# A change to a kernel

A Trainium2 kernel in raw Bass. Each change is traced through the code before it is run; then its result is given, and at the end why.

## The inputs

From the reference program:

~~~python
D_MODEL = 1024
BATCH = 1
SEQ = 256
DEPTH = 1
DEC_BATCH = 8
DEC_SEQ = 4
PAST_LEN = 256
PAGE_SIZE = 128
HEAD_DIM = 64
DSA_GROUPS = ((128, 1), (512, 4), (2048, 16))
DSA_HEADS = 4
DSA_BLOCK = 128
MOBA_HEADS = 4
MOBA_BLOCK = 256
MOBA_TOPK = 3
MOBA_Q_CHUNK = 64
ROT_DIM = HEAD_DIM // 4
ROPE_THETA = 500000.0
D_FF = -(-8 * D_MODEL // (3 * 256)) * 256
N_DSA_GROUPS = len(DSA_GROUPS)
DSA_WIDTH = N_DSA_GROUPS * DSA_HEADS * HEAD_DIM
DSA_OUT = DSA_HEADS * HEAD_DIM
MOBA_WIDTH = MOBA_HEADS * HEAD_DIM
W_IN_SPLITS = [DSA_WIDTH, 2 * DSA_WIDTH, 3 * DSA_WIDTH, 3 * DSA_WIDTH + MOBA_WIDTH,
               3 * DSA_WIDTH + 2 * MOBA_WIDTH, 3 * DSA_WIDTH + 3 * MOBA_WIDTH,
               3 * DSA_WIDTH + 3 * MOBA_WIDTH + D_MODEL]
W_IN_COLS = 3 * DSA_WIDTH + 3 * MOBA_WIDTH + 2 * D_MODEL
LN_EPS = 1e-5
ALPHA = (2 * DEPTH) ** 0.25
BETA = (8 * DEPTH) ** -0.25
kernel_name = "dilated_moba_gated_deepnorm_decoder_step"
_drawn_inputs = setup_inputs
def setup_inputs(seed: int = 0) -> dict:
    key = jax.random.key(seed)
    ks = jax.random.split(key, 24)
    f32 = jnp.float32
    nrm = lambda k, shape, s: jax.random.normal(k, shape, f32) * s
    n_pages = PAST_LEN // PAGE_SIZE
    n_used = DEC_BATCH * n_pages
    n_phys = n_used + max(1, n_used // 4)
    page_table = jax.random.permutation(ks[0], n_phys)[:n_used].reshape(DEC_BATCH, n_pages).astype(jnp.int32)
    lw = [min(w, PAST_LEN) for w, _ in DSA_GROUPS]
    return {
        'x_prompt': nrm(ks[1], (BATCH, SEQ, D_MODEL), 1.0),
        'x_sample': nrm(ks[2], (DEC_BATCH, DEC_SEQ, D_MODEL), 1.0),
        'cache_kv_a0': nrm(ks[3], (DEPTH, DEC_BATCH, lw[0], 2, DSA_HEADS, HEAD_DIM), 1.0),
        'cache_kv_a1': nrm(ks[4], (DEPTH, DEC_BATCH, lw[1], 2, DSA_HEADS, HEAD_DIM), 1.0),
        'cache_kv_a2': nrm(ks[5], (DEPTH, DEC_BATCH, lw[2], 2, DSA_HEADS, HEAD_DIM), 1.0),
        'cache_kv_b': nrm(ks[6], (DEPTH, n_phys, PAGE_SIZE, 2, MOBA_HEADS, HEAD_DIM), 1.0),
        'page_table': page_table,
        'c_prompt': nrm(ks[7], (BATCH, D_MODEL), 1.0),
        'c_sample': nrm(ks[8], (DEC_BATCH, D_MODEL), 1.0),
        'w_ada': nrm(ks[9], (DEPTH, D_MODEL, 6 * D_MODEL), 0.5 * D_MODEL ** -0.5),
        'b_ada': nrm(ks[10], (DEPTH, 6 * D_MODEL), 0.02),
        'w_in': nrm(ks[11], (DEPTH, D_MODEL, W_IN_COLS), D_MODEL ** -0.5),
        'w_pa': nrm(ks[12], (DEPTH, DSA_OUT, D_MODEL), DSA_OUT ** -0.5),
        'w_pb': nrm(ks[13], (DEPTH, MOBA_WIDTH, D_MODEL), MOBA_WIDTH ** -0.5),
        'w_o': nrm(ks[14], (DEPTH, D_MODEL, D_MODEL), BETA * D_MODEL ** -0.5),
        'ln1_g': 1.0 + nrm(ks[15], (DEPTH, D_MODEL), 0.02),
        'ln1_b': nrm(ks[16], (DEPTH, D_MODEL), 0.02),
        'w_up': nrm(ks[17], (DEPTH, D_MODEL, 2 * D_FF), D_MODEL ** -0.5),
        'w_down': nrm(ks[18], (DEPTH, D_FF, D_MODEL), BETA * D_FF ** -0.5),
        'ln2_g': 1.0 + nrm(ks[19], (DEPTH, D_MODEL), 0.02),
        'ln2_b': nrm(ks[20], (DEPTH, D_MODEL), 0.02),
    }
def setup_inputs(seed=0):
    import zlib
    import numpy as np
    out = dict(_drawn_inputs(seed))
    spreads = {}
    factors = {'cache_kv_b': 6.395, 'ln1_g': 7.707, 'ln1_b': 7.771, 'ln2_g': 8.014, 'ln2_b': 8.339}
    for name, (base, spread) in spreads.items():
        noise = np.random.default_rng([zlib.crc32(name.encode()), seed]).standard_normal(out[name].shape)
        drawn = base * np.exp(spread * noise) if base else spread * noise
        out[name] = __import__('jax').numpy.asarray(drawn.astype(out[name].dtype))
    for name, factor in factors.items():
        out[name] = (out[name] * factor).astype(out[name].dtype)
    return out
~~~

## The kernel

This version passes the check below. Parts that the changes do not touch are left out, as marked.

~~~python
import math
from contextlib import ExitStack
import concourse.bass as bass
from concourse import mybir
from concourse.alu_op_type import AluOpType as ALU
F32 = mybir.dt.float32
F32R = mybir.dt.float32r
ACT = mybir.ActivationFunctionType
D = 1024
KT = D // 128
PROMPT = 256
DEC_B, DEC_T = 8, 4
SAMPLE = DEC_B * DEC_T
TOK = PROMPT + SAMPLE
# ... lines 15 to 45 left out
def ropetables():
    import numpy as np
    inv = np.exp(np.float32(-math.log(THETA)) * np.arange(0, ROT, 2, dtype=np.float32) / np.float32(ROT)).astype(np.float32)
    pos = np.concatenate([np.arange(PROMPT), np.tile(PAST + np.arange(DEC_T), DEC_B)]).astype(np.float32)
# ... lines 50 to 58 left out
def prompt_mask(tile, group):
# ... lines 60 to 62 left out
    off = q - k
    ok = off >= 0
    if group < 3:
        ok = ok & (off <= WIN[group]) & (off % DIL[group] == 0)
# ... lines 67 to 69 left out
def sample_mask():
# ... lines 71 to 73 left out
    new_b, new_t = np.arange(SAMPLE) // DEC_T, np.arange(SAMPLE) % DEC_T
# ... lines 75 to 86 left out
C_ID, C_ONE, C_ADA = 0, 128, 256
# ... lines 88 to 96 left out
C_W32 = C_SEL + SAMPLE
C_GM = C_W32 + 32
C_END = C_GM + 2
def constants():
# ... lines 101 to 120 left out
    c[:, C_SEL:C_SEL + SAMPLE] = (b * DEC_T + t)[:, None] == np.arange(SAMPLE)[None, :]
# ... lines 122 to 151 left out
class Count:
    def __init__(self, sem):
        self.sem, self.n = sem, 0
    def up(self, ins):
        ins.then_inc(self.sem, 1)
        self.n = self.n + 1
# ... lines 158 to 194 left out
def build(nc, x_prompt, x_sample, cache_a, cache_rows, cache_b, page_table, c_prompt, c_sample, w_ada, b_ada, w_in,
# ... lines 196 to 208 left out
    xT, _ = sb("xT", [128, KT, TOK])
# ... lines 210 to 223 left out
    mod, _ = sb("mod", [128, 48, 9])
# ... lines 225 to 236 left out
    newk, _ = sb("newk", [128, 2, 4, SAMPLE], F32, o_kT + 2 * 704 * 4)
    assert 2 * 704 + 2 * 4 * SAMPLE <= 1664
# ... lines 239 to 258 left out
    rstd, _ = sb("rstd", [128, TOK], F32, o_tmp + 4 * TOK * 4)
# ... lines 260 to 268 left out
    off_mean, _ = sb("off_mean", [128, TOK], F32, o_tmp + TOK * 4)
    off_sq, _ = sb("off_sq", [128, TOK], F32, o_tmp + 2 * TOK * 4)
    h2_t, _ = sb("h2_t", [128, KT, TOK], F32, o_qkvg + 16 * TOK * 4)
# ... lines 272 to 278 left out
    ident = cst[:, C_ID:C_ID + 128]
    ones = cst[:, C_ONE:C_ONE + 128]
    assert at[0] <= nc.sbuf_usable_end
    psum = nc.alloc_psum_tensor("psum", [128, 8, 512], F32)
    def sem(name):
        return nc.alloc_semaphore(name)
# ... lines 285 to 290 left out
    hi_ready, lo_ready, half_used = sem("hi_ready"), sem("lo_ready"), sem("half_used")
# ... lines 292 to 302 left out
    qz_zero, qz_ready = sem("qz_zero"), sem("qz_ready")
    tok_turned, v_tok, k_tok = sem("tok_turned"), sem("v_tok"), sem("k_tok")
    kt_turned, kt_x, kt_y, scored_s = sem("kt_turned"), sem("kt_x"), sem("kt_y"), sem("scored_s")
    max_s, exp_s, prob_s = sem("max_s"), sem("exp_s"), sem("prob_s")
    probT_turned, probT_s, pv_s, own_added = sem("probT_turned"), sem("probT_s"), sem("pv_s"), sem("own_added")
    scored, maxed, exped, turned, prbT_a, prbT_b, pv_done, o_ready = (sem(n) for n in (
        "scored", "maxed", "exped", "turned", "prbT_a", "prbT_b", "pv_done", "o_ready"))
    oT_turned, oT_h, oT_l = sem("oT_turned"), sem("oT_h"), sem("oT_l")
    gate_ready = sem("gate_ready")
    pab_done, gated_ready, merged, merged_late, merged_hi, merged_lo = (sem(n) for n in (
        "pab_done", "gated_ready", "merged", "merged_late", "merged_hi", "merged_lo"))
    z_ready, shift_done, shift_ready, shifted, squared = (sem(n) for n in (
# ... lines 315 to 321 stand in the diff
    silu_ready, f_ready, f_hi_ready, f_lo_ready = sem("silu_ready"), sem("f_ready"), sem("f_hi_ready"), sem("f_lo_ready")
    down_done, z2_ready, z2_turned = sem("down_done"), sem("z2_ready"), sem("z2_turned")
    masks_in, new_keys = sem("masks_in"), sem("new_keys")
    half_bank = sem("half_bank")
    z2_seen, gain_split, gain_ready, diag_ready, cleared = (sem(n) for n in ("z2_seen", "gain_split", "gain_ready", "diag_ready", "cleared"))
    var2, std2, rs2, stat_ready, stat_turned, stat_kept = (sem(n) for n in ("var2", "std2", "rs2", "stat_ready", "stat_turned", "stat_kept"))
    y_full, y_done, y_done_act = sem("y_full"), sem("y_done"), sem("y_done_act")
    dve_link = Count(sem("dve_link"))
    sp_past = sem("sp_past")
    def raw_need(n, slot):
        extra = sum(1 for m in (PAB0, PAB0 + 1) if m % RAW == slot and n >= m)
        return 16 * (n // RAW + 1 + extra)
# ... lines 334 to 374 left out
    def split_hi(act, nb, slot4, rslot, hh, need, by_rows=False):
# ... lines 376 to 378 left out
        nc.scalar.activation(part(w_hi, slot4, by_rows), raw_half(rslot, hh, by_rows), ACT.Copy).then_inc(hi_ready, 1)
    def split_lo(dve, nb, slot4, rslot, hh, by_rows=False):
        dve.wait_ge(hi_ready, nb + 1)
        nc.vector.tensor_tensor(part(w_lo, slot4, by_rows), raw_half(rslot, hh, by_rows),
                                part(w_hi, slot4, by_rows).bitcast(F32), ALU.subtract).then_inc(lo_ready, 1)
# ... lines 384 to 404 left out
    SHIFT_BLOCKS = 2
    SHIFT_ORDER = (4, 5, 6, 7, 0, 1, 2, 3)
    SUM_ORDER = (4, 0, 1, 2, 3, 5, 6, 7)
    IN_QUARTERS = 6
    GAINED_BANK = ((4, 5, 6), (3, 7, 0))
    STAT_BANK = 1
    def z2_at(t, q):
        if q < 2:
            return 4 + t, 256 * q
        return (2 * q + 3 + t // 2) % 8, 256 * (t % 2)
    def down_bank(hcol, m):
# ... lines 416 to 421 stand in the diff
    @block.sync
    def _(sp):
        sp.dma_start(ctok[0:1, :], c_prompt).then_inc(c_in, 16)
        sp.dma_start(ctok[1:9, :], c_sample).then_inc(c_in, 16)
        def free_slot(n):
            m = n - RAW
            if m >= 0 and ada_chunk(m) is not None:
                sp.wait_ge(ada_used, N_ADA0 + N_ADA_MIX + N_ADA_LATE + N_ADA_BEFORE[m] + 1)
            elif m >= 0:
                sp.wait_ge(lo_ready, FIRST_HALF[m + 1])
        def load(n, slot, src, dst):
# ... lines 433 to 454 left out
        sp.dma_start(x_tok[0:SAMPLE, 2, :], x_sample.rearrange("b t d -> (b t) d")).then_inc(xs_in, 16)
# ... lines 456 to 467 left out
        sp.dma_start(pages[:], page_table.rearrange("b n -> (b n)").unsqueeze(0)).then_inc(pages_in, 16)
# ... lines 469 to 586 left out
        for t in range(3):
            nt = 128 if t < 2 else SAMPLE
# ... lines 589 to 596 left out
    def mm3(out, hi_l, lo_l, hi_r, lo_r, start, stop):
        nc.tensor.matmul(out, hi_l, hi_r, start=start, stop=False, skip_group_check=True)
        nc.tensor.matmul(out, hi_l, lo_r, start=False, stop=False, skip_group_check=True)
        return nc.tensor.matmul(out, lo_l, hi_r, start=False, stop=stop, skip_group_check=True)
    def unit_mm(pe, nb, slot, bank, rhs_ready=None, before=0):
        pe.wait_ge(lo_ready, nb + 1)
        wh, wl = part(w_hi, slot, False), part(w_lo, slot, False)
        for k in range(KT):
            if rhs_ready is not None:
                pe.wait_ge(rhs_ready, before + k + 1)
            mm = mm3(psum[:, bank, 0:TOK], wh[:, k, :], wl[:, k, :], act_hi[:, k, :], act_lo[:, k, :], k == 0, k == KT - 1)
        mm.then_inc(half_used, 1)
    def ada_mm(pe, q, src, arrived, need):
# ... lines 610 to 613 left out
        for kk in range(4):
            mm = nc.tensor.matmul(psum[32 * kk:32 * kk + 32, ADA_BANK[i], :], c_z[:, 4 * a + kk, :], src[:, kk, :],
                                  start=(a == 0), stop=(a == 1), skip_group_check=True)
        mm.then_inc(ada_used, 1)
    def ada_first(pe, q):
# ... lines 619 to 622 left out
        for kk in range(KT):
            mm = nc.tensor.matmul(psum[32 * (kk % 4):32 * (kk % 4) + 32, ADA_BANK[i], 256 * a:256 * a + 256], c_z[:, kk, :],
                                  src[:, 256 * kk:256 * kk + 256], start=(kk < 4), stop=(kk >= 4), skip_group_check=True)
# ... lines 626 to 630 left out
    def ada_turn(pe, i):
        pe.wait_ge(ada_row, i + 1)
        for hh in range(4):
            mm = nc.tensor.transpose(psum[:, ADA_BANK[i], 128 * hh:128 * hh + 128], rowbuf[:, i % 2, 128 * hh:128 * hh + 128], ident)
# ... lines 635 to 650 left out
    def _(pe):
        def keep_warm(n):
            for _ in range(n):
                nc.tensor.matmul(psum[:, 5, 0:256], ident, cst[:, 0:256], start=True, stop=True, skip_group_check=True)
# ... lines 655 to 659 left out
        keep_warm(3)
        pe.wait_ge(rows_in, 48)
        nc.tensor.transpose(psum[:, 1, 0:64], rows[:, :], cst[0:64, 0:64]).then_inc(turned_rows, 1)
        def turn_x():
            pe.wait_ge(x_in, 16)
            for t in range(2):
                for k in range(KT):
                    mm = nc.tensor.transpose(psum[:, 1 + 2 * t + k // 4, 128 * (k % 4):128 * (k % 4) + 128],
                                             x_tok[:, t, 128 * k:128 * k + 128], ident)
# ... lines 669 to 671 left out
            for k in range(KT):
                mm = nc.tensor.transpose(psum[:, 0, SAMPLE * k:SAMPLE * k + SAMPLE],
                                         x_tok[0:SAMPLE, 2, 128 * k:128 * k + 128], cst[0:SAMPLE, 0:SAMPLE])
# ... lines 675 to 677 left out
        keep_warm(4)
# ... lines 679 to 681 left out
        keep_warm(1)
        ada_turn(pe, 0)
        ada_first(pe, 2)
        keep_warm(1)
# ... lines 686 to 712 left out
        for j in range(8):
# ... lines 714 to 719 left out
            for kind in range(2):
                bank = 2 * (1 - j % 2) + kind
# ... lines 722 to 733 left out
                for t in range(2):
                    nc.tensor.transpose(psum[:, bank, 128 * t:128 * t + 128], qkvg[:, blk, 128 * t:128 * t + 128], ident)
                nc.tensor.transpose(psum[0:SAMPLE, bank, 256:384], qkvg[:, blk, PROMPT:TOK], ident).then_inc(tok_turned, 1)
        pe.wait_ge(ada_mod, 10)
        def keys_turn(i):
# ... lines 739 to 746 left out
            for n, (tile, nr, _) in enumerate(kv_pieces()):
                bank = 4 + 2 * (q % 2) + (n >= 3)
                col = 128 * n if n < 3 else (0, 64, 192)[n - 3]
                mm = nc.tensor.transpose(psum[:, bank, col:col + nr], kv_tiles(b, 0, tile)[0:nr, 0, 128 * hp:128 * hp + 128],
                                         cst[0:nr, 0:nr])
            mm.then_inc(kt_turned, 1)
        def sample_scores(quad):
# ... lines 754 to 760 left out
            for g, (c0, n, bank, o0) in enumerate(KEY_COLS):
                for q in range(4):
                    mm = nc.tensor.matmul(psum[32 * q:32 * q + 32, bank, o0:o0 + n], qz[:, g, hp, q, 16 * half:16 * half + 32],
                                          keys_at(q)[:, c0:c0 + n], start=(quad == 0 and g in (0, 2)), stop=(quad == 3),
                                          skip_group_check=True)
            mm.then_inc(scored_s, 1)
        def new_scores():
            pe.wait_ge(new_keys, 24)
            for g, (bank, o0) in enumerate(NEW_AT):
                for hp in range(2):
                    nc.tensor.matmul(psum[:, bank, o0:o0 + SAMPLE], q_rows[:, g, hp, :], newk[:, hp, g, :], start=False, stop=(hp == 1),
                                     skip_group_check=True)
# ... lines 773 to 782 left out
        def sample_probs_turn():
            pe.wait_ge(prob_s, 2)
            for n, (c0, nc_) in enumerate(S_PIECES):
                mm = nc.tensor.transpose(psum[0:nc_, 5 + n // 4, 128 * (n % 4):128 * (n % 4) + 128],
                                         s_prb[:, c0:c0 + nc_], ident)
                if n in (3, 7, 9):
                    mm.then_inc(probT_turned, 1)
        def sample_new():
            pe.wait_ge(masked_s, 1)
            for g in range(4):
                mm = nc.tensor.matmul(psum[:, 7, 256 * (g // 3):256 * (g // 3) + 256], s_prbT[0:SAMPLE, 6 + g, :],
                                      tok[0:SAMPLE, 2, 1, 256 * g:256 * g + 256], start=(g == 0), stop=(g >= 2),
                                      skip_group_check=True)
            mm.then_inc(pv_s, 1)
        def sample_values(half):
# ... lines 798 to 802 left out
            for n, (tile, nr, br) in enumerate(((0, 128, 0), (1, 128, 0), (2, 128, 0), (5, 64, 0), (3, 128, 1), (4, 128, 1))):
                for q in range(4):
                    mm = nc.tensor.matmul(psum[32 * q:32 * q + 32, 7, 256 * br:256 * br + 256],
                                          s_prbT[0:nr, n, 32 * q:32 * q + 32], kv_tiles(4 * half + q, 1, tile)[0:nr, 0, :],
                                          start=(n == 0), stop=(n in (3, 5)), skip_group_check=True)
            mm.then_inc(pv_s, 1)
        def score(u, i, n):
# ... lines 810 to 812 left out
            return nc.tensor.matmul(psum[:, 2 + c0 // 512, c0 % 512:c0 % 512 + nk],
                                    qkvg[p0:p0 + E, q_blk(g, h // 2), 128 * t:128 * t + 128],
                                    qkvg[p0:p0 + E, k_blk(g, h // 2), 0:nk], start=True, stop=True, skip_group_check=True)
# ... lines 816 to 835 left out
        def prompt_turn(u):
# ... lines 837 to 842 left out
            for n in range(cols_of(u) // 128):
                mm = nc.tensor.transpose(psum[:, turn_banks(u)[n // 4], 128 * (n % 4):128 * (n % 4) + 128],
                                         prb[:, u % 2, 128 * n:128 * n + 128], ident)
            mm.then_inc(turned, 1)
        def prompt_values(u):
# ... lines 848 to 853 left out
            for i, h in enumerate(heads):
                for g in groups:
                    for kb in range(t + 1):
                        mm = nc.tensor.matmul(psum[:, 6, E * i:E * i + E], prbT[:, u % 2, 128 * n:128 * n + 128],
                                              tok[:, kb, 1, 256 * g + E * h:256 * g + E * h + E],
                                              start=(g == groups[0] and kb == 0), stop=(g == groups[-1] and kb == t),
                                              skip_group_check=True)
                        n += 1
            mm.then_inc(pv_done, 1)
        def outputs_turn(br):
            for f in range(2):
                for t in range(2):
                    mm = nc.tensor.transpose(psum[:, 3 - br, 256 * f + 128 * t:256 * f + 128 * t + 128],
                                             o_tokens[:, t, br, 128 * f:128 * f + 128], ident)
            mm.then_inc(oT_turned, 1)
        for s in range(1, 16):
# ... lines 870 to 874 left out
                sample_probs_turn()
            elif scores_of(s):
                prompt_scores(scores_of(s))
            if 3 <= s < N_UNITS + 3:
                prompt_turn(s - 3)
            if 4 <= s < N_UNITS + 4:
                prompt_values(s - 4)
            if s in (8, 13):
                sample_values(s // 13)
            if s == 11:
                sample_new()
            if s == 14:
# ... lines 887 to 892 stand in the diff
                                  cst[:, C_SEL:C_SEL + SAMPLE], start=(f == 0), stop=True, skip_group_check=True)
        mm.then_inc(sel_done, 1)
        pe.wait_ge(o_ready, N_UNITS)
        outputs_turn(1)
        for h in range(4):
            nb = H_PAB + h
            pe.wait_ge(lo_ready, nb + 1)
            if h == 0:
                pe.wait_ge(oT_l, 2)
            if h == 1:
                pe.wait_ge(oT_l, 3)
            wh, wl = w_hi[:, nb % SPLIT, :], w_lo[:, nb % SPLIT, :]
# ... lines 905 to 915 left out
        def ones_mm(bank, src, m, first, last):
            return nc.tensor.matmul(psum[:, bank, 0:TOK], ones, src[:, m, :], start=first, stop=last)
        def sums(n):
            m = SUM_ORDER[n]
            pe.wait_ge(squared, n + 1)
            ones_mm(3, xT, m, False, n == KT - 1)
# ... lines 922 to 924 left out
        def quarter_sums(first, last):
            pe.wait_ge(squared, last)
            for bank, src in ((4, xT), (5, qkvg[:, 8:16, :])):
                for q in range(last - first):
                    mm = nc.tensor.matmul(psum[32 * q:32 * q + 32, bank, 0:TOK], cst[:, C_W32:C_W32 + 32], src[:, SUM_ORDER[first + q], :],
                                          start=(first == 0), stop=(first > 0), skip_group_check=True)
# ... lines 931 to 951 left out
        for m in range(2, KT):
# ... lines 953 to 955 left out
            if m == SHIFT_BLOCKS:
                for k in range(SHIFT_BLOCKS):
                    pe.wait_ge(z_ready, k + 1)
                    mm = ones_mm(2, xT, k, k == 0, k == SHIFT_BLOCKS - 1)
                mm.then_inc(shift_done, 1)
            if m == 6:
                quarter_sums(0, 4)
                quarter_sums(4, IN_QUARTERS)
        gather_quarters()
        sums(6)
        sums(7)
        ada_start(pe, 20)
        ada_start(pe, 21)
# ... lines 969 to 975 stand in the diff
            for k in range(KT):
                pe.wait_ge(h2_lo, H2_LO_AT[k])
                for q in range(3):
                    wh, wl = (part(w, (H_UP + q) % SPLIT, False) for w in (w_hi, w_lo))
                    mm = mm3(psum[:, UP_BANK[q], 0:TOK], wh[:, k, :], wl[:, k, :], act_hi[:, k, :], act_lo[:, k, :], k == 0, k == KT - 1)
                    if k == KT - 1:
                        mm.then_inc(half_used, 1)
            unit_mm(pe, H_UP + 3, (H_UP + 3) % SPLIT, UP_BANK[3])
        def up_pair(j, second=False):
            for q in range(4):
                nb = j * 4 + (H_UP + q)
# ... lines 987 to 1001 left out
        def z2_turn(m):
            pe.wait_ge(z2_ready, max(m + 1, 4))
            for t in range(3):
                nt = 128 if t < 2 else SAMPLE
                bank, c0 = z2_at(t, m // 2)
                c = c0 + 128 * (m % 2)
                nc.tensor.transpose(psum[0:nt, bank, c:c + 128],
                                    xT[:, m, 128 * t:128 * t + nt], ident).then_inc(z2_turned, 1)
        def z2_gain(t, half):
            nt = 128 if t < 2 else SAMPLE
            for m in range(4 * half, 4 * half + 4):
                c = 128 * (m % 4)
                nc.tensor.matmul(psum[0:nt, GAINED_BANK[half][t], c:c + 128], xT[:, m, 128 * t:128 * t + nt], diag[:, m, :],
                                 start=(m % 4 == 0), stop=False, skip_group_check=True)
        def stats_turn():
            pe.wait_ge(stat_ready, 1)
            nc.tensor.transpose(psum[0:96, STAT_BANK, 0:128], stat_cols[:].rearrange("p t c -> p (t c)").bitcast(F32), ident).then_inc(stat_turned, 1)
            pe.wait_ge(stat_kept, 1)
        def y_sums(t):
            for half in range(2):
                nc.tensor.matmul(psum[:, GAINED_BANK[half][t], :], stat_rows[32 * t:32 * t + 6, :],
                                 gain_rows[32 * t:32 * t + 6, 512 * half:512 * half + 512],
                                 start=False, stop=True, skip_group_check=True).then_inc(y_full, 1)
# ... lines 1025 to 1070 left out
    def _(act):
# ... lines 1072 to 1078 left out
        def ada_rows(i):
            act.wait_ge(ada_used, 2 * i + 2)
            nc.scalar.activation(rowbuf[:, i % 2, :], psum[:, ADA_BANK[i], :], ACT.Copy).then_inc(ada_row, 1)
        def h_leading(k):
            act.wait_ge(h_ready, k + 1)
            nc.scalar.activation(act_hi[:, k, :], qkvg[:, k, :], ACT.Copy).then_inc(h_hi, 1)
        for j in range(2):
            act.wait_ge(turned_x, j + 1)
            nc.scalar.activation(xT[:, 4 * j:4 * j + 4, 0:128], psum[:, 1 + j, :].rearrange("p (k c) -> p k c", c=128),
                                 ACT.Copy).then_inc(x_ready_act, 1)
# ... lines 1089 to 1099 left out
        for q in (0, 2, 4):
            act.wait_ge(first_done, q + 1)
            nc.scalar.activation(qkvg[:, FIRST_BLK + q, :], psum[:, q, 0:TOK], ACT.Copy).then_inc(acc_free[0] if q == 0 else v_free, 1)
        hi_static(act, 10)
        hi_static(act, 11)
        for m, c in enumerate(MIX_C):
            for hh in range(2):
# ... lines 1107 to 1109 left out
                if c in ROPED:
                    act.wait_ge(half_used, nb + 1)
                    nc.scalar.activation(qkvg[:, 2 * c + hh, :], psum[:, hh, 0:TOK], ACT.Copy).then_inc(evicted, 1)
                if nb + AHEAD < H_GATE + 2:
                    hi_static(act, nb + AHEAD)
        for j in range(8):
            act.wait_ge(tok_turned, 2 * j + 1)
            bank = 2 * (1 - j % 2)
            nc.scalar.activation(tok[:, 0:2, 1, 128 * j:128 * j + 128],
                                 psum[:, bank, 0:256].rearrange("p (t c) -> p t c", t=2), ACT.Copy)
            nc.scalar.activation(tok[0:SAMPLE, 2, 1, 128 * j:128 * j + 128], psum[0:SAMPLE, bank, 256:384],
                                 ACT.Copy).then_inc(v_tok, 1)
        def gate_copy(g):
# ... lines 1123 to 1125 left out
            nc.scalar.activation(qkvg[:, gate_slot(g), :], psum[:, g % 2, 0:TOK], ACT.Copy).then_inc(acc_free[g % 2], 1)
        for i in range(16):
# ... lines 1128 to 1130 left out
            nc.scalar.activation(keys_at(i % 4)[:, 0:384], psum[:, 4 + 2 * (i % 2), 0:384], ACT.Copy).then_inc(kt_x, 1)
# ... lines 1132 to 1137 left out
        for br, (c0, c1) in enumerate(((0, 544), (544, 832))):
            act.wait_ge(max_s, br + 1)
            nc.scalar.activation(s_prb[:, c0:c1], s_msk[:, c0:c1], ACT.Exp, bias=small[:, 4 + br:5 + br], scale=SCALE,
                                 accum_out=small[:, 6 + br:7 + br]).then_inc(exp_s, 1)
        def softmax_exp(u):
# ... lines 1143 to 1146 left out
            for i in range(len(UNITS[u][2])):
                r, n = rows_before(u) + i, keys_of(u)
                act.wait_ge(maxed, r + 1)
                nc.scalar.activation(prb[:, u % 2, i * n:i * n + n], msk[:, i * n:i * n + n], ACT.Exp,
                                     bias=small[:, 16 + r:17 + r], scale=SCALE, accum_out=small[:, 32 + r:33 + r]).then_inc(exped, 1)
        def prbT_copy(u):
# ... lines 1153 to 1156 left out
            nc.scalar.activation(prbT[:, u % 2, 0:n], psum[:, turn_banks(u)[0], 0:n], ACT.Copy).then_inc(prbT_a, 1)
# ... lines 1158 to 1160 left out
        for s in range(1, 16):
# ... lines 1162 to 1164 left out
            if s == 2:
                for n0, n1, rows_n, turned_n in ((0, 3, 128, 1), (3, 4, 64, 1), (4, 6, 128, 2), (6, 8, SAMPLE, 2), (8, 10, SAMPLE, 3)):
# ... lines 1167 to 1169 left out
                    ins = nc.scalar.activation(s_prbT[0:rows_n, n0:n1, :], src, ACT.Copy)
# ... lines 1171 to 1179 left out
        def oT_leading(br):
            act.wait_ge(oT_turned, br + 1)
            nc.scalar.activation(oT_hi[:, 2 * br:2 * br + 2, 0:PROMPT], psum[:, 3 - br, :].rearrange("p (k c) -> p k c", c=PROMPT),
                                 ACT.Copy).then_inc(oT_h, 1)
        oT_leading(0)
        act.wait_ge(sel_done, 1)
        nc.scalar.activation(oT_hi[:, :, PROMPT:TOK], psum[:, 7, 0:4 * SAMPLE].rearrange("p (k c) -> p k c", c=SAMPLE),
                             ACT.Copy).then_inc(oT_h, 1)
# ... lines 1188 to 1192 left out
        def merged_leading(m):
# ... lines 1194 to 1197 left out
            nc.scalar.activation(act_hi[:, m, :], qkvg[:, m, :], ACT.Copy).then_inc(merged_hi, 1)
# ... lines 1199 to 1206 left out
        def square(m, ready, value):
            act.wait_ge(ready, value)
            nc.scalar.activation(qkvg[:, 8 + m, :], xT[:, m, :], ACT.Square).then_inc(squared, 1)
        for m in range(KT):
            if m < AHEAD:
                hi_static(act, H_WO + m + AHEAD)
            if m == SHIFT_BLOCKS:
                act.wait_ge(shift_done, 1)
                nc.scalar.activation(shift[:], psum[:, 2, 0:TOK], ACT.Copy, scale=float(KT // SHIFT_BLOCKS)).then_inc(shift_ready, 1)
# ... lines 1216 to 1220 left out
                square(2, shifted, 7)
                square(3, shifted, 8)
                square(5, z_ready, 6)
            if m == 7:
                act.wait_ge(quarters_done, 2)
                nc.scalar.activation(part_sum[:, 0, :], psum[:, 4, 0:TOK], ACT.Copy).then_inc(quarters_x, 1)
                hi_static(act, H_UP + 3)
            if m >= 6:
                square(m, z_ready, m + 1)
            if 4 <= m < 7:
                hi_static(act, H_UP + m - 4)
# ... lines 1232 to 1238 stand in the diff
        ada_rows(11)
        def h2_leading(m):
            act.wait_ge(h2_ready, m + 1)
            nc.scalar.activation(act_hi[:, m, 0:PROMPT], h2_t[:, m, 0:PROMPT], ACT.Identity,
                                 bias=mod[:, 24 + m, 0:1]).then_inc(h2_hi, 1)
        def h2_sample_leading(part_n, k0, k1):
            act.wait_ge(h2s_ready, part_n)
            nc.scalar.activation(act_hi[:, k0:k1, PROMPT:TOK], h2_t[:, k0:k1, PROMPT:TOK], ACT.Copy).then_inc(h2_hi, 1)
        h2_leading(0)
        h2_sample_leading(1, 0, 2)
        h2_leading(1)
# ... lines 1250 to 1253 left out
        def up_pair(j, k, i):
            for q in range(4):
                nb = j * 4 + (H_UP + q)
                if q < 2:
                    act.wait_ge(half_used, nb + 1)
                    if not isinstance(j, int) or j >= 1:
                        act.wait_ge(f_ready, j * 2 + (q - 1))
                    nc.scalar.activation(silu_t[:, q, :], psum[:, q, 0:TOK], ACT.Silu).then_inc(silu_ready, 1)
                if isinstance(j, int):
                    hi_static(act, nb + AHEAD)
                else:
                    n2 = UP0 + 2 * k + 2 + q // 2
                    split_hi(act, nb + AHEAD, (H_UP + q) % SPLIT, n2 % RAW, q % 2, (i * 2 + raw_need(n2, n2 % RAW) // 16) * 16)
                if q >= 2:
# ... lines 1268 to 1273 stand in the diff
                for m in range(KT):
                    act.wait_ge(x1_scaled, m + 1)
                    nc.scalar.activation(xT[:, m, :], xT[:, m, :], ACT.Identity, bias=lnp[:, 72 + m:73 + m],
                                         scale=lnp[:, 64 + m:65 + m]).then_inc(x1_ready, 1)
        with act.Fori(1, UP_TRIPS) as i:
            for k in range(UP_PAIRS):
                up_pair(i * 3 + k, k, i)
        for j in range(UP_PAIRS * UP_TRIPS, PAIRS):
            up_pair(j, 0, 0)
        for nb in range(H_DOWN, LAST + 1):
            if nb == H_DOWN + 5:
                act.wait_ge(ln_rows_in, 16 * 7)
                nc.scalar.activation(gain_hi[:], gain_raw[:], ACT.Copy).then_inc(gain_split, 1)
            hi_static(act, nb + AHEAD)
        nc.scalar.activation(small[:, 70:71], cst[:, C_EPS:C_EPS + 1], ACT.Sqrt)
        for t in range(3):
            nt = 128 if t < 2 else SAMPLE
# ... lines 1291 to 1294 left out
        nc.scalar.activation(stat_rows[:], psum[0:96, STAT_BANK, 0:128], ACT.Copy).then_inc(stat_kept, 1)
        act.wait_ge(rs2, 2)
        for t in range(3):
            nt = 128 if t < 2 else SAMPLE
            act.wait_ge(y_full, 2 * t + 1)
            nc.scalar.activation(y_tok[0:nt, t, 0:512], psum[0:nt, GAINED_BANK[0][t], :], ACT.Copy,
                                 scale=small[0:nt, 60 + t:61 + t]).then_inc(y_done_act, 1)
    @block.vector
    def _(dve):
        V = nc.vector
        def link(ins):
            dve_link.up(ins)
            dve.wait_ge(dve_link.sem, dve_link.n)
# ... lines 1308 to 1313 left out
        def ada_add(i):
# ... lines 1315 to 1318 left out
            link(V.tensor_reduce(summed, by_group, mybir.AxisListType.X, ALU.add))
            if i < 4:
                V.tensor_tensor(mod[:, 0:16, :].rearrange("p (s m) c -> p s m c", s=2)[:, :, 2 * i:2 * i + 2, :],
                                summed.rearrange("p (s m) c -> p s m c", s=2),
                                lnp[:, 0:16].rearrange("p (s m) -> p s m", s=2)[:, :, 2 * i:2 * i + 2].unsqueeze(3)
                                .broadcast_to([128, 2, 2, 9]), ALU.add).then_inc(ada_mod, 1)
                return
            V.tensor_tensor(mod[:, 4 * j:4 * j + 4, :], summed,
                            lnp[:, 4 * j:4 * j + 4].unsqueeze(2).broadcast_to([128, 4, 9]), ALU.add).then_inc(ada_mod, 1)
        def modulate_samples(dst, src, k, sh, sc):
            by_b = lambda i: mod[:, 8 * i + k:8 * i + k + 2, 1:9].unsqueeze(3).broadcast_to([128, 2, DEC_B, DEC_T])
            d4 = dst[:, k:k + 2, PROMPT:TOK].rearrange("p k (b t) -> p k b t", t=DEC_T)
            s4 = src[:, k:k + 2, PROMPT:TOK].rearrange("p k (b t) -> p k b t", t=DEC_T)
            link(V.tensor_tensor(d4, s4, by_b(sc), ALU.mult))
            link(V.tensor_tensor(d4, d4, by_b(sh), ALU.add))
        def modulate_prompt(dst, src, m, sh, sc, done):
            V.tensor_scalar(dst[:, m, 0:PROMPT], src[:, m, 0:PROMPT], mod[:, 8 * sc + m, 0:1], mod[:, 8 * sh + m, 0:1],
                            ALU.mult, ALU.add).then_inc(done, 1)
        def rest_of(src, m, leading, done):
            dve.wait_ge(leading, m + 1)
            V.tensor_tensor(act_lo[:, m, :], src[:, m, :], act_hi[:, m, :].bitcast(F32), ALU.subtract).then_inc(done, 1)
        def modulate_pair(p):
            dve.wait_ge(ada_mod, p + 1)
            modulate_samples(qkvg, xT, 2 * p, 0, 1)
            modulate_prompt(qkvg, xT, 2 * p, 0, 1, h_ready)
            modulate_prompt(qkvg, xT, 2 * p + 1, 0, 1, h_ready)
        for j in range(2):
            dve.wait_ge(turned_x, j + 3)
            V.tensor_copy(xT[:, 4 * j:4 * j + 4, 128:256],
                          psum[:, 3 + j, :].rearrange("p (k c) -> p k c", c=128)).then_inc(x_ready_dve, 1)
        dve.wait_ge(turned_x, 5)
        V.tensor_copy(xT[:, :, PROMPT:TOK], psum[:, 0, 0:256].rearrange("p (k c) -> p k c", c=SAMPLE)).then_inc(x_ready_dve, 1)
# ... lines 1351 to 1383 left out
        def rope_last(blk, ru, hh):
            dve.wait_ge(sin_done, ru + 1)
            dve.wait_ge(cos_done, ru + 1)
            V.tensor_tensor(block_at(qkvg, blk), block_at(qkvg, blk), rope_t[:, hh, :], ALU.add).then_inc(roped, 1)
        def queries_by_row(g):
            for hp in range(2):
                for h2 in range(2):
                    dst = qz[E * h2:E * h2 + E, g, hp, :, :].rearrange("p q (s c) -> p q s c", c=16)
                    dst = dst[:, :, 0:3:2, 8 * hp + 4 * h2:8 * hp + 4 * h2 + 4]
                    src = qkvg[E * h2:E * h2 + E, q_blk(g, hp), PROMPT:TOK].rearrange("p (s q t) -> p q s t", s=2, t=4)
# ... lines 1394 to 1420 left out
        for j in range(8):
            dve.wait_ge(tok_turned, 2 * j + 2)
            bank = 3 - 2 * (j % 2)
            V.tensor_copy(tok[:, 0:2, 0, 128 * j:128 * j + 128], psum[:, bank, 0:256].rearrange("p (t c) -> p t c", t=2))
            V.tensor_copy(tok[0:SAMPLE, 2, 0, 128 * j:128 * j + 128], psum[0:SAMPLE, bank, 256:384]).then_inc(k_tok, 1)
        dve.wait_ge(masks_in, 16)
        for i in range(16):
# ... lines 1428 to 1435 left out
            if i == 9:
                dve.wait_ge(ada_mod, 10)
                gain, bias = (lnp[:, c:c + 8].unsqueeze(2).broadcast_to([128, 8, 9]) for c in (48, 56))
                link(V.tensor_tensor(mod_t[:, :, :], mod[:, 32:40, :], bias, ALU.mult))
                link(V.tensor_tensor(mod[:, 24:32, :], mod[:, 24:32, :], mod_t[:, :, :], ALU.add))
                link(V.tensor_tensor(mod[:, 32:40, :], mod[:, 32:40, :], gain, ALU.mult))
        dve.wait_ge(scored_s, 4)
        for j, (c0, c1, bank, o0) in enumerate(((0, 448, 2, 0), (448, 544, 3, 0), (544, 832, 3, 96))):
            ins = V.tensor_tensor_reduce(s_msk[:, c0:c1], psum[:, bank, o0:o0 + c1 - c0], cst[:, C_MS + c0:C_MS + c1],
                                         1.0, -3.0e38, ALU.add, ALU.max, small[:, j:j + 1])
# ... lines 1446 to 1449 left out
        def softmax_max(u):
# ... lines 1451 to 1457 left out
            for i in range(len(heads)):
                r = rows_before(u) + i
                src = psum[:, 2:5, :].rearrange("p b c -> p (b c)")[:, score_col(u, i):score_col(u, i) + n]
                link(V.tensor_tensor_reduce(msk[:, i * n:i * n + n], src, cst[:, m0:m0 + n], 1.0, -3.0e38, ALU.add, ALU.max,
# ... lines 1462 to 1480 left out
        def own_rows(part):
# ... lines 1482 to 1485 left out
            pick = cst[:, c:c + 4].unsqueeze(2).broadcast_to([128, 4, E])
            dst = min(part, 1)
            for br in range(2):
                ins = V.tensor_tensor(o_masked[:, dst, 256 * br:256 * br + 256].rearrange("p (j e) -> p j e", e=E),
                                      psum[:, 7, 256 * br:256 * br + 256].rearrange("p (j e) -> p j e", e=E), pick, ALU.mult)
            ins.then_inc(masked_s, 1)
            if part > 0:
                dve.wait_ge(masked_s, part + 1)
                ins = V.tensor_tensor(o_masked[:, 0, :], o_masked[:, 0, :], o_masked[:, 1, :], ALU.add)
# ... lines 1495 to 1498 left out
        def oT_rest(br):
            dve.wait_ge(oT_h, 1 if br == 0 else 3)
            V.tensor_tensor(oT_lo[:, 2 * br:2 * br + 2, 0:PROMPT], psum[:, 3 - br, :].rearrange("p (k c) -> p k c", c=PROMPT),
                            oT_hi[:, 2 * br:2 * br + 2, 0:PROMPT].bitcast(F32), ALU.subtract).then_inc(oT_l, 1)
# ... lines 1503 to 1525 left out
        V.tensor_tensor(oT_lo[:, :, PROMPT:TOK], psum[:, 7, 0:4 * SAMPLE].rearrange("p (k c) -> p k c", c=SAMPLE),
                        oT_hi[:, :, PROMPT:TOK].bitcast(F32), ALU.subtract).then_inc(oT_l, 1)
        oT_rest(1)
        def merged_rest(m):
            dve.wait_ge(merged_hi, m + 1)
            V.tensor_tensor(act_lo[:, m, :], qkvg[:, m, :], act_hi[:, m, :].bitcast(F32), ALU.subtract).then_inc(merged_lo, 1)
        def merged_sum(m):
            dve.wait_ge(gated_ready, 12 + m % 4 + 1)
            V.tensor_tensor(qkvg[:, m, :], qkvg[:, m, :], gated[:, m % 4, :], ALU.add).then_inc(merged_late, 1)
# ... lines 1535 to 1560 left out
        def residual(m, bank, gi, done):
            g3 = mod[:, 8 * gi + m, 1:9].unsqueeze(2).broadcast_to([128, DEC_B, DEC_T])
            t3 = h_t[:, m % 2, 0:SAMPLE].rearrange("p (b t) -> p b t", t=DEC_T)
            p3 = psum[:, bank, PROMPT:TOK].rearrange("p (b t) -> p b t", t=DEC_T)
            link(V.tensor_tensor(t3, p3, g3, ALU.mult))
            link(V.tensor_tensor(xT[:, m, PROMPT:TOK], xT[:, m, PROMPT:TOK], h_t[:, m % 2, 0:SAMPLE], ALU.add))
            V.scalar_tensor_tensor(xT[:, m, 0:PROMPT], psum[:, bank, 0:PROMPT], mod[:, 8 * gi + m, 0:1], xT[:, m, 0:PROMPT],
                                   ALU.mult, ALU.add).then_inc(done, 1)
        dve.wait_ge(x_scaled, 1)
        for m in range(KT):
            if m < KT - 1:
                dve.wait_ge(half_used, H_WO + m + 1)
            if m >= 4:
                dve.wait_ge(shifted, m - 3)
            if m == KT - 1:
                dve.wait_ge(quarters_done, 2)
                V.tensor_copy(part_sum[:, 1, :], psum[:, 5, 0:TOK]).then_inc(quarters_sq, 1)
                dve.wait_ge(half_used, H_WO + m + 1)
            residual(m, WO_BANK[m], 2, z_ready)
# ... lines 1580 to 1596 stand in the diff
            V.tensor_tensor(act_lo[:, k0:k1, PROMPT:TOK], h2_t[:, k0:k1, PROMPT:TOK], act_hi[:, k0:k1, PROMPT:TOK].bitcast(F32),
                            ALU.subtract).then_inc(h2_lo, 1)
        def h2_rest(m):
# ... lines 1600 to 1621 stand in the diff
        def up_pair(j, k):
            for q in range(4):
                nb = j * 4 + (H_UP + q)
                fi = j * 2 + (q - 2)
                if q >= 2:
                    dve.wait_ge(half_used, nb + 1)
                    dve.wait_ge(silu_ready, fi + 1)
                    if not isinstance(j, int) or j >= 1:
                        dve.wait_ge(f_lo_ready, fi - 1)
                    bank = UP_BANK[q] if isinstance(j, int) and j == 0 else q % 2
                    V.tensor_tensor(f_t[:, q - 2, :], psum[:, bank, 0:TOK], silu_t[:, q - 2, :], ALU.mult).then_inc(f_ready, 1)
                if isinstance(j, int):
# ... lines 1634 to 1636 left out
                if q >= 2:
                    dve.wait_ge(f_hi_ready, fi + 1)
                    V.tensor_tensor(block_at(f_lo, fi), f_t[:, q - 2, :], block_at(f_hi, fi).bitcast(F32), ALU.subtract).then_inc(f_lo_ready, 1)
# ... lines 1640 to 1655 left out
        for nb in range(H_DOWN, H_DOWN + 11):
            if nb == H_DOWN + 6:
                dve.wait_ge(gain_split, 1)
                link(V.tensor_tensor(gain_lo[:], gain_raw[:], gain_hi[:].bitcast(F32), ALU.subtract))
                link(V.tensor_scalar(gain_raw[:], gain_hi[:].bitcast(F32), cst[0:96, C_GM:C_GM + 1], None, ALU.mult))
                V.scalar_tensor_tensor(gain_rows[:], gain_lo[:].bitcast(F32), cst[0:96, C_GM + 1:C_GM + 2], gain_raw[:],
                                       ALU.mult, ALU.add).then_inc(gain_ready, 1)
# ... lines 1663 to 1668 left out
        def piece(t, q):
            nt = 128 if t < 2 else SAMPLE
            bank, c = z2_at(t, q)
            return dve_link.up(V.bn_stats(st6[0:nt, t, q, :], psum[0:nt, bank, c:c + 256]))
# ... lines 1673 to 1676 left out
        dve.wait_ge(dve_link.sem, dve_link.n)
# ... lines 1678 to 1683 left out
        for t in range(3):
            nt = 128 if t < 2 else SAMPLE
            dve.wait_ge(z2_turned, 3 * 7 + (2, 2, 3)[t])
            piece(t, 3)
            dve.wait_ge(dve_link.sem, dve_link.n)
# ... lines 1689 to 1692 left out
        link(V.tensor_copy(cols[:, :, :, 0:2], by_tile.unsqueeze(3).broadcast_to([128, 3, 2, 2])))
        V.tensor_tensor(cols[:, :, :, 2], by_tile, cols[:, :, :, 0].bitcast(F32), ALU.subtract).then_inc(stat_ready, 1)
        V.reciprocal(small[:, 60:62], small[:, 51:55:2]).then_inc(rs2, 1)
        V.reciprocal(small[0:SAMPLE, 62:63], small[0:SAMPLE, 55:56]).then_inc(rs2, 1)
        dve.wait_ge(rs2, 2)
        for t in range(3):
            nt = 128 if t < 2 else SAMPLE
# ... lines 1700 to 1703 left out
    def _(pool):
# ... lines 1705 to 1717 left out
        for g in range(4):
            for hp in range(2):
                nc.gpsimd.tensor_copy(newk[:, hp, g, :], qkvg[:, k_blk(g, hp), PROMPT:TOK]).then_inc(new_keys, 1)
        for h2 in range(2):
            pool.wait_ge(new_keys, 8 * h2 + 8)
            for g in range(4):
                for hp in range(2):
                    dst = q_rows[E * h2:E * h2 + E, g, hp, :].rearrange("p (q s c) -> p q s c", s=2, c=16)
                    src = qkvg[E * h2:E * h2 + E, q_blk(g, hp), PROMPT:TOK].rearrange("p (s q t) -> p q s t", s=2, t=4)
                    nc.gpsimd.tensor_copy(dst[:, :, :, 8 * hp + 4 * h2:8 * hp + 4 * h2 + 4], src).then_inc(new_keys, 1)
        pool.wait_ge(new_keys, 24)
        nc.gpsimd.tensor_scalar(xT[:], xT[:], ALPHA, None, ALU.mult).then_inc(x_scaled, 1)
        for kind, turned_to, done in ((0, k_tok, stored_k), (1, v_tok, stored_v)):
            pool.wait_ge(turned_to, 8)
            for g in range(4):
                lo = PROMPT - (min(WIN[g], PROMPT) if g < 3 else PROMPT)
# ... lines 1734 to 1737 left out
                src = tok[0:SAMPLE, 2, kind, 256 * g:256 * g + 256]
                pool.dma_start(dst, src).then_inc(done, 16)
        for m in range(4):
            pool.wait_ge(gated_ready, 4 + m + 1)
            nc.gpsimd.tensor_tensor(qkvg[:, m, :], qkvg[:, m, :], gated[:, m, :], ALU.add).then_inc(merged, 1)
        pool.wait_ge(shift_ready, 1)
        for m in SHIFT_ORDER:
            if m < 4:
                pool.wait_ge(z_ready, m + 1)
            nc.gpsimd.tensor_tensor(xT[:, m, :], xT[:, m, :], shift[:], ALU.subtract).then_inc(shifted, 1)
        steps = Count(pool_step)
        def step(ins):
# ... lines 1750 to 1762 stand in the diff
            hs4 = hs.rearrange("p k (b t) -> p k b t", t=DEC_T)
            by_batch = lambda i: mod[:, 8 * i + k0:8 * i + k1, 1:9].unsqueeze(3).broadcast_to([128, nk, DEC_B, DEC_T])
# ... lines 1765 to 1777 stand in the diff
            nc.gpsimd.tensor_tensor(xT[:, m, :], xT[:, m, :], rstd[:], ALU.mult).then_inc(x1_scaled, 1)
        pool.wait_ge(stored_k, 16 * N_POOL_STORES)
        pool.wait_ge(stored_v, 16 * N_POOL_STORES)
        nc.gpsimd.memset(gain_raw[:], 0.0).then_inc(cleared, 1)
        pool.dma_start(gain_cols[:], ln2_g.rearrange("a (j p) -> p (a j)", p=128), allow_slow_non_contiguous=True).then_inc(ln_rows_in, 16)
        pool.wait_ge(cleared, 1)
        for t in range(3):
            pool.dma_start(gain_raw[32 * t:32 * t + 3, :], ln2_g.broadcast_to([3, D])).then_inc(ln_rows_in, 16)
            pool.dma_start(gain_raw[32 * t + 3:32 * t + 6, :], ln2_b.broadcast_to([3, D])).then_inc(ln_rows_in, 16)
        pool.wait_ge(ln_rows_in, 16 * 7)
        for m in range(KT):
            nc.gpsimd.tensor_scalar(diag[:, m, :], ident, gain_cols[:, m:m + 1], None, ALU.mult).then_inc(diag_ready, 1)
# ... lines 1790 to 1797 left out
_OUTS = [(1, PROMPT, D), (DEC_B, DEC_T, D)] + \
        [(1, 1, min(w, PROMPT), 2, 4, E) for w in WIN] + [(1, 1, PROMPT, 2, 4, E)] + \
# ... lines 1800 to 1825 left out
~~~

## The check

Each version is built for the chip and then run in the instruction-level simulator with its race detector on. The run must end, and the outputs must be finite and agree with the reference within bounds. A version can fail by a data race, a semaphore race, a deadlock, NaN or inf, wrong values, a read of memory that it has not written, or a refusal by the build. The simulator fills memory that was never written with NaN and refuses most reads of bytes that still belong to an earlier tile.

## Change 1, to the kernel above

~~~diff
--- before.py
+++ after.py
@@ -315,7 +315,7 @@
         "z_ready", "shift_done", "shift_ready", "shifted", "squared"))
     sums_done, off_ready, var_ready, std_ready, rstd_ready = (sem(n) for n in (
         "sums_done", "off_ready", "var_ready", "std_ready", "rstd_ready"))
-    centred = sem("centred")
+    centred, centred_pe = sem("centred"), sem("centred_pe")
     quarters_done, quarters_x, quarters_sq = sem("quarters_done"), sem("quarters_x"), sem("quarters_sq")
     centred_s, h2s_ready, pool_step, x1_scaled = (sem(n) for n in ("centred_s", "h2s_ready", "pool_step", "x1_scaled"))
     x1_ready, h2_ready, h2_hi, h2_lo = (sem(n) for n in ("x1_ready", "h2_ready", "h2_hi", "h2_lo"))
@@ -416,6 +416,7 @@
         return 4 * (1 - hcol) + m
     AHEAD = SPLIT
     UP_BANK = (0, 1, 4, 5)
+    CENTRE_BANK = (3, 6)
     H2_HI_AT = (1, 3, 4, 6, 7, 8, 9, 10)
     H2_LO_AT = (2, 3, 5, 6, 7, 8, 9, 10)
     block = ctx.enter_context(nc.Block())
@@ -887,6 +888,7 @@
                 pe.wait_ge(o_ready, 8)
                 pe.wait_ge(maxed, 16)
                 outputs_turn(0)
+                keep_warm(2)
         pe.wait_ge(own_added, 1)
         for f in range(4):
             mm = nc.tensor.matmul(psum[:, 7, SAMPLE * f:SAMPLE * f + SAMPLE], o_masked[:, 0, 128 * f:128 * f + 128],
@@ -969,7 +971,15 @@
         ada_ring(pe, ADA2)
         ada_ring(pe, ADA2 + 1)
         ada_turn(pe, 10)
+        def centre_block(m, bank):
+            nc.tensor.matmul(psum[:, bank, 0:PROMPT], ident, xT[:, m, 0:PROMPT], start=True, stop=False, skip_group_check=True)
+            nc.tensor.matmul(psum[:, bank, 0:PROMPT], ident, off_mean[:, 0:PROMPT], start=False, stop=True,
+                             skip_group_check=True).then_inc(centred_pe, 1)
+        pe.wait_ge(off_ready, 2)
+        pe.wait_ge(var_ready, 1)
+        centre_block(2, CENTRE_BANK[0])
         ada_turn(pe, 11)
+        centre_block(3, CENTRE_BANK[1])
         def first_up_pair():
             pe.wait_ge(z_ready, KT)
             pe.wait_ge(lo_ready, H_UP + 3)
@@ -1232,7 +1242,7 @@
         nc.scalar.activation(small[:, 70:71], cst[:, C_EPS:C_EPS + 1], ACT.Sqrt)
         act.wait_ge(sums_done, 1)
         nc.scalar.activation(off_sq[:], psum[:, 3, 0:TOK], ACT.Square).then_inc(off_ready, 1)
-        nc.scalar.activation(off_mean[:], psum[:, 3, 0:TOK], ACT.Copy).then_inc(off_ready, 1)
+        nc.scalar.activation(off_mean[:], psum[:, 3, 0:TOK], ACT.Copy, scale=-1.0).then_inc(off_ready, 1)
         act.wait_ge(var_ready, 1)
         nc.scalar.activation(rstd[:], off_sq[:], ACT.Sqrt, bias=cst[:, C_EPS:C_EPS + 1]).then_inc(std_ready, 1)
         ada_rows(10)
@@ -1268,6 +1278,7 @@
                     fi = j * 2 + (q - 2)
                     act.wait_ge(f_ready, fi + 1)
                     nc.scalar.activation(block_at(f_hi, fi), f_t[:, q - 2, :], ACT.Copy).then_inc(f_hi_ready, 1)
+        act.wait_ge(centred, 4)
         for j in range(3):
             up_pair(j, j, 0)
             if j == 2:
@@ -1580,17 +1591,15 @@
             lo_static(dve, H_WO + m + AHEAD)
         dve.wait_ge(off_ready, 1)
         V.tensor_tensor(off_sq[:], psum[:, 6, 0:TOK], off_sq[:], ALU.subtract).then_inc(var_ready, 1)
-        def centre_pair(m):
-            x2 = xT[:, m:m + 2, 0:PROMPT]
-            dve_link.up(V.tensor_tensor(x2, x2, off_mean[:, 0:PROMPT].unsqueeze(1).broadcast_to([128, 2, PROMPT]), ALU.subtract))
-        dve.wait_ge(off_ready, 2)
-        centre_pair(0)
         dve.wait_ge(std_ready, 1)
         V.reciprocal(rstd[:], rstd[:]).then_inc(rstd_ready, 1)
         dve.wait_ge(rstd_ready, 1)
-        dve.wait_ge(dve_link.sem, dve_link.n)
         def h2_scaled(m):
-            V.scalar_tensor_tensor(h2_t[:, m, 0:PROMPT], xT[:, m, 0:PROMPT], mod[:, 32 + m, 0:1], rstd[:, 0:PROMPT],
+            off = xT[:, m, 0:PROMPT]
+            if m in (2, 3):
+                dve.wait_ge(centred_pe, m - 1)
+                off = psum[:, CENTRE_BANK[m - 2], 0:PROMPT]
+            V.scalar_tensor_tensor(h2_t[:, m, 0:PROMPT], off, mod[:, 32 + m, 0:1], rstd[:, 0:PROMPT],
                                    ALU.mult, ALU.mult).then_inc(h2_ready, 1)
         def h2_sample_rest(nth, k0, k1):
             dve.wait_ge(h2_hi, nth)
@@ -1600,22 +1609,21 @@
             dve.wait_ge(h2_hi, H2_HI_AT[m])
             V.scalar_tensor_tensor(act_lo[:, m, 0:PROMPT], h2_t[:, m, 0:PROMPT], mod[:, 24 + m, 0:1], act_hi[:, m, 0:PROMPT].bitcast(F32),
                                    ALU.add, ALU.subtract).then_inc(h2_lo, 1)
+        dve.wait_ge(centred, 1)
         h2_scaled(0)
         h2_scaled(1)
         h2_rest(0)
+        h2_scaled(2)
         h2_sample_rest(2, 0, 2)
         h2_rest(1)
-        centre_pair(2)
-        dve.wait_ge(dve_link.sem, dve_link.n)
-        h2_scaled(2)
         h2_scaled(3)
         h2_rest(2)
         h2_sample_rest(5, 2, KT)
         for m in range(4, KT):
+            h2_rest(m - 1)
             if m in (4, 6):
-                dve.wait_ge(centred, m // 2 - 1)
+                dve.wait_ge(centred, m // 2)
             h2_scaled(m)
-            h2_rest(m - 1)
         h2_rest(KT - 1)
         ada_add(10)
         ada_add(11)
@@ -1750,13 +1758,14 @@
             steps.up(ins)
             pool.wait_ge(pool_step, steps.n)
         xs = xT[:, :, PROMPT:TOK]
-        pool.wait_ge(off_ready, 2)
-        nc.gpsimd.tensor_tensor(xs, xs, off_mean[:, PROMPT:TOK].unsqueeze(1).broadcast_to([128, KT, SAMPLE]),
-                                ALU.subtract).then_inc(centred_s, 1)
         def centre(m):
             x2 = xT[:, m:m + 2, 0:PROMPT]
             nc.gpsimd.tensor_tensor(x2, x2, off_mean[:, 0:PROMPT].unsqueeze(1).broadcast_to([128, 2, PROMPT]),
-                                    ALU.subtract).then_inc(centred, 1)
+                                    ALU.add).then_inc(centred, 1)
+        pool.wait_ge(off_ready, 2)
+        centre(0)
+        nc.gpsimd.tensor_tensor(xs, xs, off_mean[:, PROMPT:TOK].unsqueeze(1).broadcast_to([128, KT, SAMPLE]),
+                                ALU.add).then_inc(centred_s, 1)
         def h2_sample(k0, k1):
             nk = k1 - k0
             hs, by_token = h2_t[:, k0:k1, PROMPT:TOK], rstd[:, PROMPT:TOK].unsqueeze(1).broadcast_to([128, nk, SAMPLE])
@@ -1765,13 +1774,15 @@
             step(nc.gpsimd.tensor_tensor(hs, xT[:, k0:k1, PROMPT:TOK], by_token, ALU.mult))
             step(nc.gpsimd.tensor_tensor(hs4, hs4, by_batch(4), ALU.mult))
             nc.gpsimd.tensor_tensor(hs4, hs4, by_batch(3), ALU.add).then_inc(h2s_ready, 1)
-        centre(4)
         pool.wait_ge(centred_s, 1)
         pool.wait_ge(rstd_ready, 1)
         h2_sample(0, 2)
         h2_sample(2, KT)
+        centre(4)
         centre(6)
-        pool.wait_ge(centred, 2)
+        pool.wait_ge(centred_pe, 2)
+        centre(2)
+        pool.wait_ge(centred, 4)
         pool.wait_ge(h2_lo, KT + 2)
         pool.wait_ge(f_ready, 2)
         for m in range(KT):
~~~

### Trace

1. Hunks in order.
- Semaphore `centred_pe` is added.
- `CENTRE_BANK = (3, 6)` is added.
- `keep_warm(2)` goes after `outputs_turn(0)` at s = 14 and writes bank 5, columns 0:256.
- TensorE gets `centre_block(2, 3)` and `centre_block(3, 6)` around `ada_turn(pe, 11)`.
- `off_mean` is stored negated.
- ScalarE waits `centred` 4 before its up loop.
- VectorE loses `centre_pair`, reads blocks 2 and 3 from PSUM, and has a new order of `h2_scaled` and `h2_rest`.
- GpSimd changes subtract to add and runs `centre(0)`, the samples, the two `h2_sample` calls, `centre(4)`, `centre(6)`, `centre(2)`.

2. Sign of `off_mean`. The write is `ACT.Copy, scale=-1.0` from bank 3. Printed readers are `centre` with `ALU.add`, the sample add with `ALU.add`, and the accumulating second matmul in `centre_block`. All three give x minus mean. The variance uses `off_sq`, the square of bank 3 itself, so it keeps its sign. No printed reader keeps the old sense.

3. Is every part of `xT` centred exactly once? `centre(0)` covers blocks 0,1; `centre(4)` 4,5; `centre(6)` 6,7; `centre(2)` 2,3. Each spans columns 0:256. Columns 256:288 of all eight blocks get the sample add. Blocks 2 and 3 in PSUM are copies, so `xT` itself still needs `centre(2)`, and it has it. The later multiply by `rstd` follows `pool.wait_ge(centred, 4)`.

4. Counts of `centred`. GpSimd alone increments it: 1 after blocks 0,1; 2 after 4,5; 3 after 6,7; 4 after 2,3. VectorE waits 1 before `h2_scaled(0)`, then `m // 2`: 2 at m = 4 and 3 at m = 6. These match the new GpSimd order. `centred_pe` rises to 1 then 2 by TensorE, and `m - 1` gives 1 and 2 for m = 2 and 3. One producer each, monotone, so no foreign increment can meet a wait.

5. Bank 3 under `centre_block(2)`. It held the sum read by the two ScalarE activations; both have completed at `off_ready` 2, which TensorE waits on. Bank 6 held the sum of squares read by VectorE's variance subtract; `pe.wait_ge(var_ready, 1)` covers it before either block. Could the two ada chunks in flight use 3 or 6? `ADA_BANK` is left out; `ada_start(pe, 20)` and `ada_start(pe, 21)` directly follow `sums(7)` while both sums are still to be read, which speaks against it. The first up pair uses banks 0, 1, 4, 5, so it does not land on the centred copies.

6. Accumulation flags. For each bank the first matmul has `start=True` on columns 0:256 and the second `start=False` on the same columns. The Trainium skill's PSUM page says the first clears the written bits of the bank and the second adds where they are set. The intervening `ada_turn(11)` falls between two complete groups. The product is ident.T @ x + ident.T @ (-mean), shape [128, 256], 1 KiB of a 2 KiB bank. Operands are in SBUF and the output in PSUM, which is legal.

7. Data read by `centre_block`. `xT[:, 2]` and `xT[:, 3]` were last written by residual and shift. TensorE already passed `squared` for all eight blocks, and those squares read the final `xT`. `off_mean` is covered by `off_ready` 2. The next writer of these prompt columns is `centre(2)`, behind `pool.wait_ge(centred_pe, 2)`. The sample add runs at the same time on columns 256:288, which are disjoint bytes. That protects both directions.

8. `centre(0)` on GpSimd overwrites blocks 0,1. Previous readers are the TensorE sums and the squares; `off_ready` 2 follows `sums_done`, which follows them. The next reader, `h2_scaled(0)`, follows `centred` 1. `h2_sample` touches only sample columns and waits `centred_s` 1 and `rstd_ready` 1. Dropping VectorE's `off_ready` 2 wait removes nothing, since VectorE no longer reads `off_mean`.

9. VectorE operands. `scalar_tensor_tensor` takes `psum[:, 3 or 6, 0:256]`, a pointer scalar from `mod`, and `rstd` in SBUF. Only one tensor input is in PSUM, which is what the PSUM page allows. The removed `dve_link` increments and waits go together, as `Count` computes its values at build time.

10. Deadlock over the h2 order. ScalarE runs `h2_leading(0)`, sample part 1, `h2_leading(1)`; the middle is left out, but `H2_HI_AT` implies block 2, sample part 2, block 3 and so on. VectorE: scaled 0, 1; rest 0 needs `h2_hi` 1; scaled 2 needs `centred_pe` 1; sample rest needs 2; rest 1 needs 3; scaled 3 needs `centred_pe` 2; rest 2 needs 4; sample rest needs 5. At m = 4, rest 3 needs 6, which needs `h2_ready` 4, already issued. At m = 5, rest 4 needs 7, which needs `h2_ready` 5, from scaled 4. The last, rest 7, needs 10, from scaled 7. Each wait looks backwards.

11. Cross waits. `centred_pe` 2 lies behind `ada_turn(11)`, which needs `ada_rows(11)`; ScalarE issues that before `h2_leading(0)` and depends there on no h2 step. Sample part 2 needs `h2_sample(2, KT)`, now ahead of `centre(4)`. ScalarE's `centred` 4 needs `centre(2)`, which precedes GpSimd's `h2_lo` and `f_ready` waits. No cycle closes.

12. Why does ScalarE wait there? `off_mean` sits in the o_tmp region, at o_tmp + TOK*4; the placement of `silu_t` is left out. If `silu_t` reuses those bytes, its first write now follows every `off_mean` reader: GpSimd's last is `centre(2)`, and TensorE's precede it through `centred_pe` 2. The first `f_t` write follows `silu_ready`, so it is protected too.

13. `keep_warm(2)` at s = 14. Does someone still need bank 5? Sample transposes in bank 5 belong to an early step, and their ScalarE copies feed `sample_values` at s = 8. Prompt transposes go to `turn_banks(u)`, which is left out. Widths suggest 12 units (o_ready 8 for branch 0, 16 rows in all), so unit 11 is turned in this same step, just before. Scores hold 2 to 4, values 6, sample values 7.

14. If unit 11 were in bank 5, nothing printed between `prompt_turn(11)` and `keep_warm` waits for its copy: the visible waits are `o_ready` 8 and `maxed` 16. If unit 10 were there, `prompt_values(10)` already consumed copied `prbT`, so it would be safe. The deciding definition is unseen, so this stays an open risk and not a finding.

15. Weighing. The centring rewrite closes on every printed line: signs, counts, banks and buffer reuse. The riskiest new access in it is `centre_block` on banks 3 and 6, closed by `pe.wait_ge(off_ready, 2)` and `pe.wait_ge(var_ready, 1)`. What remains is the warm-up write to bank 5, which would show as a data race if bank 5 held unit 11. The forecast is a pass, with that race as the main alternative.

Verdict before the run: it passes the check (chance of passing: 70 in 100).

### Result

The version passed the check. It also gave the right result on a Trainium2 chip.

## Why change 1 passed

A near version failed with a data race:

~~~text
RaceCondition: Single-core race (core 0)
WRITE(silu_t_94) without proper synchronization with prior op READ(off_mean_106) which is Pool instruction #100, but this WRITE is only synchronized with Pool instructions through #99.
Prior Instruction I-6766 :  PL TensorTensor wait:S[centred_pe]>=2 out=[dt.float32@xT_49_set+576:[[2304, 128], [288, 2], [1, 256]]] in=[dt.float32@xT_49_set+576:[[2304, 128], [288, 2], [1, 256]], dt.float32@off_mean_106_set:[[288, 128], [0, 2], [1, 256]]] op=AluOpType.add  update:S[centred]++1
[cut]
~~~

From that version to this one:

~~~diff
--- before.py
+++ after.py
@@ -1279,4 +1279,5 @@
                     act.wait_ge(f_ready, fi + 1)
                     nc.scalar.activation(block_at(f_hi, fi), f_t[:, q - 2, :], ACT.Copy).then_inc(f_hi_ready, 1)
+        act.wait_ge(centred, 4)
         for j in range(3):
             up_pair(j, j, 0)
~~~

The danger is reuse of SBUF bytes. The near version's message pairs a write of `silu_t` with a Pool read of `off_mean`, so the two overlap. The read is I-6766: input `xT` at +576 (2 × 288, block 2), waiting `centred_pe` 2 and incrementing `centred`, which is `centre(2)`, the last printed reader of `off_mean`. The cut message does not show the writer; it is likely a ScalarE `ACT.Silu` in `up_pair(0, 0, 0)`.

The two versions differ in one line, `act.wait_ge(centred, 4)`. Without it ScalarE is ordered behind Pool only through instruction #99, likely `centre(6)`: VectorE waits `centred` 3 before `h2_scaled(6)`, and ScalarE then waits `h2_ready`. No printed wait ahead of the first `ACT.Silu` carries `centre(2)`, the fourth increment, to ScalarE; the `x1_scaled` wait comes only at `j == 2`. The added wait does, and ScalarE's later writes follow it on its in-order queue.

In the kernel before the change, VectorE's `centre_pair(2)` stood ahead of `h2_scaled(2)`, so `h2_ready` carried that read to ScalarE. Pool's `centre(4)` and `centre(6)` were carried by VectorE's `centred` waits.

The rule: a write into reused bytes must be ordered after the last read of the old contents. The race detector enforces it; the overlap comes from its message, since the placement of `silu_t` is not printed.

The trace in hindsight. Step 12 decided it: "its first write now follows every `off_mean` reader", with `centre(2)` as Pool's last. It held the overlap as an if; the near version's message confirms it. Step 15 ranks `centre_block` on banks 3 and 6 as riskiest, while the known failure of a near version lies at step 12's wait; the two PSUM waits it cites were not removed in any run shown. Step 5 on `ADA_BANK` and steps 13 and 14 on `turn_banks` and the count of 12 units rested on left-out lines or a guess. The simulator pass settles that `keep_warm(2)` on bank 5 raises no race there, and the chip run gave the right result; the bank layout itself stays unprinted.

To carry over. When a change moves the last read of a temporary buffer to another engine or later in its queue, check which write reuses those bytes and whether a wait on that last read, not on an earlier increment of the same semaphore, stands before it.
